# A change to a kernel

A Trainium2 kernel in Tile. Each change is traced through the code before it is run; then its result is given, and at the end why.

## The inputs

From the reference program:

~~~python
D_MODEL = 1024
BATCH = 1
SEQ = 512
DEPTH = 2
GRID_W = 64
CTX_LEN = 256
EPS = 1e-6
FOURIER_HEADS = 4
FOURIER_HEAD_DIM = D_MODEL // 8
FOURIER_WIDTH = FOURIER_HEADS * FOURIER_HEAD_DIM
HEAD_DIM = 64
N_Q_HEADS = (D_MODEL // 2) // HEAD_DIM
N_KV_HEADS = 2
GQA_GROUP = N_Q_HEADS // N_KV_HEADS
ATTN_WIDTH = N_Q_HEADS * HEAD_DIM
KV_WIDTH = N_KV_HEADS * HEAD_DIM
Q_END = FOURIER_WIDTH + ATTN_WIDTH
IN_WIDTH = Q_END + 2 * KV_WIDTH
MIX_WIDTH = FOURIER_WIDTH + ATTN_WIDTH
WINDOW = 128
BLOCK = 128
ROPE_THETA = 10000.0
POOL_WINDOWS = (2, 4, 8, 16)
POOL_GROUP = D_MODEL // len(POOL_WINDOWS)
FFN_HIDDEN = ((-(-8 * D_MODEL // 3)) + 255) // 256 * 256
N_EVEN = (DEPTH + 1) // 2
N_ODD = DEPTH // 2
kernel_name = "hybrid_fourier_window_pool_dit"
_drawn_inputs = setup_inputs
def setup_inputs(seed: int = 0) -> dict:
    key = jax.random.key(seed)
    ks = jax.random.split(key, 18)
    f32 = jnp.float32
    def nrm(k, shape, s=1.0):
        return s * jax.random.normal(k, shape, f32)
    return {
        'x': nrm(ks[0], (BATCH, SEQ, D_MODEL)),
        'c': nrm(ks[1], (BATCH, D_MODEL)),
        'ctx': nrm(ks[2], (BATCH, CTX_LEN, D_MODEL)),
        'c_ctx': nrm(ks[3], (D_MODEL,)),
        'ada_w': nrm(ks[4], (DEPTH, D_MODEL, 6 * D_MODEL), 0.5 * D_MODEL ** -0.5),
        'ada_b': nrm(ks[5], (DEPTH, 6 * D_MODEL), 0.02),
        'norm_mix_g': 1.0 + nrm(ks[6], (DEPTH, D_MODEL), 0.05),
        'norm_ffn_g': 1.0 + nrm(ks[7], (DEPTH, D_MODEL), 0.05),
        'mix_in_w': nrm(ks[8], (N_EVEN, D_MODEL, IN_WIDTH), D_MODEL ** -0.5),
        'mix_out_w': nrm(ks[9], (N_EVEN, MIX_WIDTH, D_MODEL), MIX_WIDTH ** -0.5),
        'attn_sink': nrm(ks[10], (N_EVEN, N_Q_HEADS), 0.5),
        'pool_w': nrm(ks[11], (N_ODD, len(POOL_WINDOWS), POOL_GROUP, POOL_GROUP), POOL_GROUP ** -0.5),
        'pool_scale': 1.0 + nrm(ks[12], (N_ODD, D_MODEL), 0.1),
        'ffn_w1': nrm(ks[13], (DEPTH, D_MODEL, FFN_HIDDEN), D_MODEL ** -0.5),
        'ffn_w3': nrm(ks[14], (DEPTH, D_MODEL, FFN_HIDDEN), D_MODEL ** -0.5),
        'ffn_w2': nrm(ks[15], (DEPTH, FFN_HIDDEN, D_MODEL), FFN_HIDDEN ** -0.5),
        'final_g': 1.0 + nrm(ks[16], (D_MODEL,), 0.05),
    }
def setup_inputs(seed=0):
    import zlib
    import numpy as np
    out = dict(_drawn_inputs(seed))
    spreads = {}
    factors = {'ctx': 3.798, 'norm_mix_g': 3.625, 'norm_ffn_g': 2.669, 'attn_sink': 8.0}
    for name, (base, spread) in spreads.items():
        noise = np.random.default_rng([zlib.crc32(name.encode()), seed]).standard_normal(out[name].shape)
        drawn = base * np.exp(spread * noise) if base else spread * noise
        out[name] = __import__('jax').numpy.asarray(drawn.astype(out[name].dtype))
    for name, factor in factors.items():
        out[name] = (out[name] * factor).astype(out[name].dtype)
    return out
~~~

## The kernel

This version passes the check below. Parts that the changes do not touch are left out, as marked.

~~~python
from contextlib import ExitStack
import concourse.bass as bass
import concourse.tile as tile
from concourse import mybir
from concourse.masks import make_identity
from concourse._compat import with_exitstack
F32 = mybir.dt.float32
F32R = mybir.dt.float32r
BF16 = mybir.dt.bfloat16
AF = mybir.ActivationFunctionType
ALU = mybir.AluOpType
AX = mybir.AxisListType
PSUM = bass.MemoryType.PSUM
P = 128
T = 512
L = 256
KT = 8
D = 1024
NHID = 22
GROUPS = [(0, 8), (8, 8), (16, 6)]
QUARTERED = (frozenset(range(6, NHID)), frozenset(range(4, NHID)))
NA = 16
EPS = 1e-6
WINS = (2, 4, 8, 16)
NEG = -1e38
@with_exitstack
def kernel_body(
    ctx: ExitStack,
# ... lines 29 to 50 left out
):
    nc = tc.nc
    cp = ctx.enter_context(tc.tile_pool(name="cp", bufs=1))
    wp_ = ctx.enter_context(tc.tile_pool(name="wp", bufs=3))
    pb = ctx.enter_context(tc.tile_pool(name="pb", bufs=2))
    mm = ctx.enter_context(tc.tile_pool(name="mm", bufs=3, space=PSUM))
    fl = ctx.enter_context(tc.tile_pool(name="fl", bufs=1, space=PSUM))
    wide = ExitStack()
    ss = wide.enter_context(tc.tile_pool(name="ss", bufs=2, space=PSUM))
    def act(out, in_, func=AF.Copy, **kw):
        return nc.scalar.activation(out=out, in_=in_, func=func, **kw)
    DVE, ACT, PE = mybir.EngineType.DVE, mybir.EngineType.Activation, mybir.EngineType.PE
    def last(engine):
        return next(q for q in reversed(nc.cur_bb.bb.instructions) if q.engine == engine)
    def pinned(engine, f, *a):
        with tc.issue_after(last(engine)):
            f(*a)
    def f32(ap):
        return ap.bitcast(F32)
    def big(name):
        return pb.tile([P, 4, T], F32R, tag="b8", bufs=4, name=name)
    def pick(pool, tag):
        return pb if tag == "tmp" else pool
    cond_sb = cp.tile([P, KT, 2], F32, name="cond_sb")
    nc.sync.dma_start(out=cond_sb, in_=cond)
    h = cp.tile([P, KT, T], F32, name="h")
    for i, j in ((0, 2), (2, 4), (4, 6), (6, 8)):
        nc.sync.dma_start(out=h[:, i:j, :], in_=xT[:, i:j, :])
    adaB_sb = cp.tile([P, 2, 48], F32, name="adaB_sb")
    g_sb = cp.tile([P, 6, KT], F32, name="g_sb")
    sink_sb = cp.tile([P, 8], F32, name="sink_sb")
    ones = cp.tile([P, P], F32, name="ones")
    nc.vector.memset(ones, 1.0)
    eps = cp.tile([P, 1], F32, name="eps")
    nc.vector.memset(eps, EPS)
    ident = cp.tile([P, P], F32, name="ident")
    make_identity(nc, ident)
    identb = cp.tile([P, P], BF16, name="identb")
    nc.vector.tensor_copy(identb, ident)
    mask_f = wp_.tile([P, 2, P], F32, tag="whi", bufs=3, name="mask_f")
# ... lines 91 to 95 left out
    mask = cp.tile([P, 2, P], BF16, name="mask")
    nc.vector.tensor_copy(mask, mask_f)
    nsink = cp.tile([P, 8], F32, name="nsink")
    condB = cp.tile([P, D], F32, name="condB")
    def raw_tile(n, name):
        return wp_.tile([P, n], F32, tag="raw", bufs=4, name=name)
    alt = {"pool": None}
    class Stream:
        def __init__(self, units, LD=4, LS=2):
            self.units, self.LD, self.LS, self.raw, self.ready, self.used = units, LD, LS, [], [], 0
            self.whole, self.slots = {i for i, u in enumerate(units) if len(u) > 2}, 0
        def load(self, n):
            while len(self.raw) < min(n, len(self.units)):
                src, m = self.units[len(self.raw)][:2]
                self.raw.append(raw_tile(m, "w_r"))
                nc.sync.dma_start(out=self.raw[-1], in_=src)
        def fill(self, used):
            while len(self.ready) < min(used + self.LS, len(self.units)):
                k = len(self.ready)
                if k in self.whole:
                    break
                self.load(k + 1)
                self.ready.append(self.split(self.raw[k]))
            self.load(used + self.LD)
        def split(self, src):
            n = src.shape[-1]
            hi, lo = self.slots_for(n)
            act(hi, src)
            nc.vector.tensor_tensor(lo, src, f32(hi), op=ALU.subtract)
            return hi, lo
        def slots_for(self, n):
            pool, t = (wp_, "") if alt["pool"] is None or self.slots % 2 == 0 else (alt["pool"], "2")
            self.slots += 1
            return [pool.tile([P, n], F32R, tag=w + t, bufs=3, name=m) for w, m in (("whi", "w_h"), ("wlo", "w_l"))]
        def take(self, n):
            k = len(self.ready)
            self.load(k + n)
            self.ready += [None] * n
            return self.raw[k:k + n]
        def skip(self, n):
            self.used += n
            self.load(self.used + self.LD)
        def get(self):
            self.used += 1
            self.fill(self.used)
            return self.ready[self.used - 1]
        def peek(self, n):
            self.load(self.used + n + 1)
            return self.raw[self.used + n]
    def passes(acc, w, m, start, stop, shared=False):
        (wh, wl), (mh, ml) = w, m
        nc.tensor.matmul(acc, wh, mh, start=start, stop=False, skip_group_check=shared)
        nc.tensor.matmul(acc, wl, mh, start=False, stop=False, skip_group_check=shared)
        nc.tensor.matmul(acc, wh, ml, start=False, stop=stop, skip_group_check=shared)
    def ada_load(src, alloc):
        units = []
        for u in range(4):
            units.append(alloc())
            nc.sync.dma_start(out=units[-1], in_=src[:, 2 * u:2 * u + 2, :].rearrange("p k c -> p (k c)"))
        return units
    def ada_cols(rows, ps2, nt, ncond):
        for t in range(nt):
            nc.tensor.transpose(ps2[:, t * P:(t + 1) * P], rows[:, t * P:(t + 1) * P], ident)
        red = cp.tile([P, nt, ncond], F32, tag=f"adared{nt}", bufs=2, name="red")
        v = ps2.rearrange("p (t g c) -> p t c g", t=nt, g=4, c=32)[:, :, 0:ncond, :]
        nc.vector.tensor_reduce(out=red, in_=v, op=ALU.add, axis=AX.X)
        return red
    ada = [cp.tile([P, 48], F32, name=f"ada{l}") for l in range(2)]
    class AdaCols:
        def __init__(self, blocks):
            self.tasks = [(l, t) for l, t0 in blocks for t in range(t0, t0 + 8)]
            self.raw, self.done, self.alone = [], 0, False
        def load(self, n):
            while len(self.raw) < min(n, len(self.tasks)):
                l, t = self.tasks[len(self.raw)]
                self.raw.append(pf.tile([P, 1024], F32, tag="adar", bufs=1, name="ada_r") if self.alone
                                else raw_tile(1024, "ada_r"))
                nc.sync.dma_start(out=self.raw[-1], in_=adaR[48 * l + t])
        def step(self, ahead=1):
            if self.done == len(self.tasks):
                return
            self.load(self.done + 1)
            (l, t), r = self.tasks[self.done], self.raw[self.done]
            nc.vector.scalar_tensor_tensor(out=r, in0=r, scalar=1.0, in1=condB, op0=ALU.mult, op1=ALU.mult,
                                           accum_out=ada[l][:, t:t + 1])
            self.done += 1
            if t % 8 == 7:
                c = slice(t - 7, t + 1)
                nc.vector.tensor_tensor(ada[l][:, c], ada[l][:, c], adaB_sb[:, l, c], op=ALU.add)
            self.load(self.done + ahead)
    class Norm:
        def __init__(self, pool, n, warm_at=1, sq=("tmp", 8, "tmp", 8), eng=None, direct=1, pool_at=()):
            self.pool_at = pool_at
            self.pool, self.n, self.warm_at, self.sq, self.eng = pool, n, warm_at, sq, eng
            self.nacc, self.parts = KT - direct, []
        def add(self, kt, src):
            sq, n = self.sq, self.n
            tag, bufs = sq[:2] if kt else sq[2:]
            s = pick(self.pool, tag).tile([P, n], F32, tag=tag, bufs=bufs, name="sq")
            if kt in self.pool_at:
                nc.gpsimd.tensor_tensor(s, src, src, op=ALU.mult)
            else:
                act(s, src, AF.Square)
            if kt == self.warm_at:
                warm = cp.tile([P, 1], F32, tag="warm", bufs=2, name="warm")
                act(warm, s[:, 0:1], AF.Sqrt)
            if kt == 0 or kt >= self.nacc:
                self.parts.append(s)
            else:
                (self.eng or nc.vector).tensor_tensor(self.parts[0], self.parts[0], s, op=ALU.add)
        def rstd_cols(self, ps=None):
            if ps is None:
                ps = mm.tile([P, 512], F32, tag="mm", name="nrm_ps")
            nb = self.n // P
            for m, src_ in enumerate(self.parts):
                for b in range(nb):
                    nc.tensor.matmul(ps[:, b:b + 1], src_[:, b * P:(b + 1) * P], ones[:, 0:1],
                                     start=(m == 0 and b == 0), stop=(m == len(self.parts) - 1 and b == nb - 1))
            std = cp.tile([P, nb], F32, tag="stdc", bufs=2, name="std")
            act(std, ps[:, 0:nb], AF.Sqrt, scale=1.0 / D, bias=eps)
            rs = cp.tile([P, nb], F32, tag="stdc", bufs=2, name="rs")
            nc.vector.reciprocal(out=rs, in_=std)
            return rs
        def rstd_short(self):
            rs = self.rstd_cols()
            bc = mm.tile([P, 512], F32, tag="mm", name="bc_ps")
            for b in range(self.n // P):
                nc.tensor.matmul(bc[:, b * P:(b + 1) * P], rs[:, b:b + 1].broadcast_to([P, P]), ident, start=True,
                                 stop=True)
            return bc
        def rstd(self, evac=False, banks=None):
            n, nb = self.n, self.n // P
            R = 32 * nb
            ps = banks[0] if banks else mm.tile([P, 512], F32, tag="mm", name="nrm_ps")
            for m, src_ in enumerate(self.parts):
                for b in range(nb):
                    nc.tensor.matmul(ps[32 * b:32 * b + 32, 0:P], ones[:, 0:32], src_[:, b * P:(b + 1) * P],
                                     start=(m == 0), stop=(m == len(self.parts) - 1), tile_position=(0, 32 * b))
            self.summed = last(PE)
            std = cp.tile([P, P], F32, tag="std", bufs=2, name="std")
            act(std[:R], ps[:R, 0:P], AF.Sqrt, scale=1.0 / D, bias=eps[:R])
            rs = cp.tile([P, P], F32, tag="std", bufs=2, name="rs")
            nc.vector.reciprocal(out=rs[:R], in_=std[:R])
            bc = banks[1] if banks else mm.tile([P, 512], F32, tag="mm", name="bc_ps")
# ... lines 240 to 244 left out
            rstd = self.pool.tile([P, n], F32, tag="Uh" if n == T else "gr", bufs=1, name="rstd")
            act(rstd, bc[:, :n])
            return rstd
    class Lead:
        def __init__(self, l, A, alloc, wb):
            self.l, self.A, self.alloc, self.hs = l, A, alloc, []
            self.wb = [wb[:, 0:P], wb[:, P:2 * P]]
        def shift(self, m, raw):
            for k in range(KT):
                b, r = ada[self.l][:, 24 + k:25 + k], raw[:, k * P:(k + 1) * P]
                if k == 0:
                    nc.vector.tensor_scalar_mul(self.wb[m], r, b)
                else:
                    nc.vector.scalar_tensor_tensor(out=self.wb[m], in0=r, scalar=b, in1=self.wb[m], op0=ALU.mult,
                                                   op1=ALU.add)
        def add(self, kt):
            hi, lo = self.alloc(kt, 0), self.alloc(kt, 1)
            scaled(h[:, kt, :], self.A[:, kt:kt + 1], hi, lo)
            self.hs.append((hi, lo))
        def product(self):
# ... lines 265 to 267 left out
            self.hp = ss.tile([P, 1024], F32, tag="s", name="h_ps")
# ... lines 269 to 273 left out
            ps = mm.tile([P, 512], F32, tag="mm", name="sh_ps")
            for m in range(2):
                nc.tensor.matmul(ps[:, m:m + 1], self.wb[m], ones[:, 0:1], start=True, stop=True)
            b = cp.tile([P, 2], F32, tag="lb", bufs=1, name="lb")
            act(b, ps[:, 0:2])
            self.b = b
        def result(self, rstd, sf):
            rb = sf("rb")
            act(rb, rstd)
            z1 = sf("z1")
            nc.vector.tensor_tensor(z1, self.hp[:, 0:512], rb, op=ALU.mult)
            si = sf("si")
            act(si, z1, AF.Silu, bias=self.b[:, 0:1])
            z3 = sf("z3")
            nc.vector.tensor_tensor(z3, self.hp[:, 512:1024], rb, op=ALU.mult)
            av = sf("av")
            nc.vector.scalar_tensor_tensor(out=av, in0=z3, scalar=self.b[:, 1:2], in1=si, op0=ALU.add, op1=ALU.mult)
            return av
    def scaled(h_, a, hi, lo):
        act(hi, h_, scale=a)
        nc.vector.scalar_tensor_tensor(out=lo, in0=h_, scalar=a, in1=f32(hi), op0=ALU.mult, op1=ALU.subtract)
    def norm_apply(pool, src, n, rstd, A, B, hi, lo, late=None, u=None):
        if u is None:
            u = pb.tile([P, n], F32, tag="tmp", bufs=8, name="nrm_u")
        nc.vector.scalar_tensor_tensor(out=u, in0=src, scalar=A, in1=rstd, op0=ALU.mult, op1=ALU.mult)
        act(hi, u, AF.Identity, bias=B)
        if late:
            late()
        def low():
            nc.vector.scalar_tensor_tensor(out=lo, in0=u, scalar=B, in1=f32(hi), op0=ALU.add, op1=ALU.subtract)
        if late is None:
            low()
        return low
    def scale_cols(l, t0, gi, name):
        a = cp.tile([P, KT], F32, name=name)
        nc.vector.scalar_tensor_tensor(out=a, in0=ada[l][:, t0:t0 + KT], scalar=1.0, in1=g_sb[:, gi, :],
                                       op0=ALU.add, op1=ALU.mult)
        return a
    def ffn_units(l):
        u = []
        for gi, (j0, nj) in enumerate(GROUPS):
            for j in range(j0, j0 + nj):
                whole = (True,) if j in QUARTERED[l] else ()
                u += [(w1[l, j], 1024) + whole, (w3[l, j], 1024) + whole]
            u += [(w2a[l, gi, dt] if gi < 2 else w2b[l, dt], nj * P) for dt in range(KT)]
        return u
    def wo_unit(dt, half):
        return wo[dt][:, half * 512:half * 512 + 512], 512
    ws = Stream([(wf[i], 1024) for i in range(4)] + [wo_unit(dt, half) for half in range(2) for dt in range(KT)]
                + ffn_units(0) + [(wp[0], 1024), (wp[1], 1024)] + ffn_units(1))
    with ExitStack() as es:
        pa = es.enter_context(tc.tile_pool(name="pa", bufs=1))
        pt = es.enter_context(tc.tile_pool(name="pt", bufs=2))
        def sl(name, n=512, dt=F32, tag="tmp", bufs=8):
            return pick(pt, tag).tile([P, n], dt, tag=tag, bufs=bufs, name=name)
        condS = sl("condS", n=256, tag="gr", bufs=1).rearrange("p (k c) -> p k c", k=KT)
        nc.vector.memset(condS, 0.0)
        act(condS[:, :, 0:2], cond_sb, AF.Silu)
        warm = cp.tile([P, 1], F32, tag="warm", bufs=2, name="warm")
        act(warm, condS[:, 0, 0:1], AF.Sqrt, scale=0.0)
        nx = Norm(pt, T, warm_at=None, direct=3, pool_at=(1, 4))
        for k in range(KT):
            nx.add(k, h[:, k, :])
        xn = []
        s1 = ss.tile([P, 1024], F32, tag="s", name="s_kv")
        s2 = ss.tile([P, 1024], F32, tag="s", name="s_cx")
# ... lines 340 to 342 left out
        XH, XL = [[big(n) for _ in range(2)] for n in ("XH", "XL")]
        perm_sb = pa.tile([P, P], F32, name="perm_sb")
# ... lines 345 to 347 left out
        def unit():
            nu[0] += 1
            return raw_tile(512, "ada_q") if nu[0] % 3 == 0 else sl("ada_q", tag="q", bufs=8)
        adau = []
        def ada_rows(units, ps, n):
            for u, r in enumerate(units):
                for k in range(2):
                    kt = 2 * u + k
                    g = kt % 4
                    nc.tensor.matmul(ps[32 * g:32 * g + 32, :], condS[:, kt, :], r[:, k * n:(k + 1) * n],
                                     start=(kt < 4), stop=(kt >= 4), tile_position=(0, 32 * g))
        def mod_rows(kt):
            ada_rows(adau[kt], misc[:, 0:256], 256)
            rows = sl("rows", n=256)
            act(rows, misc[:, 0:256])
            return rows
        def mod_cols(kt, rows):
            red = ada_cols(rows, misc[:, 256:512], 2, 2)
            m = cp.tile([P, 2, 2], F32, name=f"mcol{kt}")
            b = adaB_sb[:, 0, kt:kt + 9:8]
            nc.vector.tensor_tensor(m, red, b.unsqueeze(2).broadcast_to([P, 2, 2]), op=ALU.add)
            a = cp.tile([P, 2], F32, name=f"acol{kt}")
            nc.vector.tensor_scalar(a, m[:, 1, :], 1.0, g_sb[:, 0, kt:kt + 1], op0=ALU.add, op1=ALU.mult)
            mcols.append((a, m))
        wkv = []
        war = []
        def load_kt(kt):
            raw = sl("wa_r", n=774, tag="d3", bufs=8)[:, 0:768]
            adau.append(ada_load(adaP[kt], unit))
            if kt == 0:
                nc.sync.dma_start(out=adaB_sb, in_=adaB)
                nc.sync.dma_start(out=g_sb, in_=gains)
            nc.sync.dma_start(out=raw, in_=wa[kt])
            war.append(raw)
        wsp = []
        def split_w(kt):
            raw = war[kt]
            wh = wp_.tile([P, 512], F32R, tag="whi", bufs=3, name="wa_h")
            act(wh, raw[:, 0:512])
            wl = wp_.tile([P, 512], F32R, tag="wlo", bufs=3, name="wa_l")
            nc.vector.tensor_tensor(wl, raw[:, 0:512], f32(wh), op=ALU.subtract)
            if kt % 2 == 0:
                wkv.append([sl("wkv", n=640, dt=F32R, tag="p", bufs=10) for _ in range(2)])
            kh, kl = [t[:, (kt % 2) * 256:(kt % 2) * 256 + 256] for t in wkv[-1]]
            act(kh, raw[:, 512:768])
            nc.vector.tensor_tensor(kl, raw[:, 512:768], f32(kh), op=ALU.subtract)
            wsp.append((wh, wl, kh, kl))
        def prep_x(kt):
            a, m = mcols[kt]
            xh, xl = XH[kt // 4][:, kt % 4, :], XL[kt // 4][:, kt % 4, :]
            norm_apply(pt, h[:, kt, :], T, rstd_x, a[:, 0:1], m[:, 0, 0:1], xh, xl)
            xn.append((xh, xl))
        def project_x(kt, tiles):
            wh, wl, kh, kl = wsp[kt]
            for j in tiles:
                if j < 2:
                    w = (kh[:, j * P:(j + 1) * P], kl[:, j * P:(j + 1) * P])
                else:
                    w = (wh[:, (j - 2) * P:(j - 1) * P], wl[:, (j - 2) * P:(j - 1) * P])
                passes(accs[j], w, xn[kt], kt == 0, kt == KT - 1)
        cn = []
        def prep_ctx(kt):
            a, m = mcols[kt]
            c = sl("cn", dt=F32R, tag="gf"[kt % 2], bufs=(2, 4)[kt % 2])
            ch, cl = c[:, 0:L], c[:, L:2 * L]
            norm_apply(pt, ctx_v[kt], L, rstd_c, a[:, 1:2], m[:, 0, 1:2], ch, cl)
            cn.append((ch, cl))
        def project_ctx(kt):
            for j in range(2):
                c0 = (kt % 2) * 256 + j * P
                w = [t[:, c0:c0 + P] for t in wkv[kt // 2]]
                passes(s2[:, j * L:(j + 1) * L], w, cn[kt], kt == 0 and j == 0, kt == KT - 1 and j == 1)
        dh, dl = [], []
        def dft_constants():
            for c0, n in ((0, 772), (772, 774)):
                dr = raw_tile(n, "dft_r")
                nc.sync.dma_start(out=dr, in_=dft[:, c0:c0 + n])
                a = sl("dh", n=774, dt=F32R, tag="d3", bufs=8)
                act(a[:, :n], dr)
                b = sl("dl", n=774, dt=F32R, tag="d3", bufs=8)
                nc.vector.tensor_tensor(b[:, :n], dr, f32(a[:, :n]), op=ALU.subtract)
                dh.append(a)
                dl.append(b)
        acol = AdaCols([(0, 16), (0, 24), (0, 32)])
        for kt in range(3):
            load_kt(kt)
        r0 = last(ACT)
        with tc.issue_after(nx.summed):
            rows = mod_rows(0)
        mod_cols(0, rows)
        a0 = last(DVE)
        prep_x(0)
        with tc.issue_after(a0), tc.issue_after(r0):
# ... lines 441 to 443 left out
        accs += [mm.tile([P, 512], F32, tag="mm", name=f"q_ps{j}") for j in range(3)]
        accs.append(fl.tile([P, 512], F32, tag="fl", name="q_ps3"))
        rows = mod_rows(1)
        for kt in range(KT):
# ... lines 448 to 466 left out
            if kt == 5:
                ncx = Norm(pt, L, sq=("g", 2, "f", 4))
                for k in range(KT):
                    ncx.add(k, ctx_v[k])
# ... lines 471 to 479 left out
        KH = [sl(f"KH{i}", n=774, dt=F32R, tag="d3", bufs=8) for i in range(2)]
        KL = [sl(f"KL{i}", n=774, dt=F32R, tag="d3", bufs=8) for i in range(2)]
        QS = [sl(f"QS{i}", dt=F32R, tag="q", bufs=8) for i in range(8)]
        VS = pa.tile([P, 6, 2, 64], F32, name="VS")
        def take(src, sw):
            r0 = sl("r_0", n=640, tag="p", bufs=10)[:, 0:512]
            act(r0, src)
            return r0, sw
        def swap(r0, sw):
            nc.tensor.matmul(sw, perm_sb, r0, start=True, stop=True)
            t1 = sl("r_t1")
            nc.gpsimd.tensor_tensor(t1, r0, Ct, op=ALU.mult)
            return t1, sw
        def rot(t1, sw):
            t2 = sl("r_t2")
            nc.vector.tensor_tensor(t2, sw, St, op=ALU.mult)
            r = sl("r_r")
            nc.vector.tensor_tensor(r, t1, t2, op=ALU.add)
            return r
        def split_k(src, c0, n):
            for kv in range(2):
                a, b = slice(64 * kv, 64 * kv + 64), slice(64 - 64 * kv, 128 - 64 * kv)
                act(KH[kv][a, c0:c0 + n], src[a, :])
                nc.vector.tensor_tensor(KL[kv][a, c0:c0 + n], src[a, :], f32(KH[kv][a, c0:c0 + n]), op=ALU.subtract)
                act(KH[kv][b, c0:c0 + n], src[a, :])
                act(KL[kv][b, c0:c0 + n], f32(KL[kv][a, c0:c0 + n]))
        def split_q(j, r):
            for kv in range(2):
                a, b = slice(64 * kv, 64 * kv + 64), slice(64 - 64 * kv, 128 - 64 * kv)
                q = QS[4 * kv + j]
                act(q[a, :], r[a, :])
                nc.vector.tensor_tensor(q[b, :], r[a, :], f32(q[a, :]), op=ALU.subtract)
        def values(c, v, vp):
            n = v.shape[-1] // P
            for b in range(n):
                nc.tensor.transpose(vp[:, b * P:(b + 1) * P], v[:, b * P:(b + 1) * P], ident)
            act(VS[:, c:c + n, :, :].rearrange("p b k d -> p (b k d)"), vp)
# ... lines 517 to 536 left out
        def dcon(t, c0, n, rows=P):
            return (dh[t][:rows, c0:c0 + n], dl[t][:rows, c0:c0 + n])
        CD, SD = dcon(0, 0, P), dcon(0, P, P)
        CE = [dcon(0, 256 + 258 * i, 258) for i in range(2)]
        SO = [dcon(1, 258 * i, 258) for i in range(2)]
        RW = dcon(1, 516, 258, rows=2)
        us = []
        def fourier_in(i):
            w = ws.get()
            fp = fl.tile([P, 512], F32, tag="fl", name="f_ps")
            for kt in range(KT):
                s_ = slice(kt * P, (kt + 1) * P)
                passes(fp, (w[0][:, s_], w[1][:, s_]), xn[kt], kt == 0, kt == KT - 1)
                if kt == KT - 1:
                    us.append(sl("f_sb", tag="f", bufs=4))
                    act(us[-1], fp)
                yield
        def fourier_dft(i):
            f = us[i]
            U = sl("U", n=514, tag="ft", bufs=4)
# ... lines 557 to 565 left out
            gp = fl.tile([P, 512], F32, tag="fl", name="g_ps")
# ... lines 567 to 574 left out
            ep = fl.tile([P, 512], F32, tag="fl", name="e_ps")
# ... lines 576 to 587 left out
            op = fl.tile([P, 512], F32, tag="fl", name="o_ps")
# ... lines 589 to 597 left out
        def blocks(i):
            return [b for b in (i - 1, i, i + 1) if 0 <= b < 4]
        def scores(i, jp, s_, st):
# ... lines 601 to 606 left out
            sp = ss.tile([P, 1024], F32, tag="s", name="s_ps")
# ... lines 608 to 623 left out
        def recip(jp, nm, sm):
            d4 = sl("d4", n=4, tag="d4", bufs=2)
            nc.vector.tensor_tensor(d4.rearrange("p (k j) -> p k j", k=2), nm.rearrange("p (k j) -> p k j", k=2),
                                    sink_sb.rearrange("p (k j) -> p k j", k=2)[:, :, 2 * jp:2 * jp + 2], op=ALU.add)
            e4 = sl("e4", n=4, tag="e4", bufs=2)
            act(e4, d4, AF.Exp)
            s4 = sl("s4", n=4, tag="s4", bufs=2)
            nc.vector.tensor_tensor(s4, sm, e4, op=ALU.add)
            r4 = sl("r4", n=4, tag="r4", bufs=4)
            nc.vector.reciprocal(out=r4, in_=s4)
            return r4
        def attn_out(i, jp, st):
            kbs = blocks(i) + [4, 5]
            N = len(kbs)
            nm, sm, Ps = st
            def turn(n):
                tp = mm.tile([P, 512], F32, tag="mm", name="t_ps")
                for c in range(4):
                    nc.tensor.transpose(tp[:, c * P:(c + 1) * P], Ps[c][:, n * P:(n + 1) * P], ident)
                th = sl("th")
                act(th, tp)
                return th
            ops = mm.tile([P, 512], F32, tag="mm", name="pv_ps")
# ... lines 647 to 672 left out
        def mix_part(dt, half, mh, ml):
            w = ws.get()
            acc = (fl if half == 0 else mm).tile([P, 512], F32, tag="fl" if half == 0 else "mm", name="mo_ps")
            for k in range(4):
                s_ = slice(k * P, (k + 1) * P)
                passes(acc, (w[0][:, s_], w[1][:, s_]), (mh[:, k, :], ml[:, k, :]), k == 0, k == 3)
                if k == 3:
                    nc.vector.scalar_tensor_tensor(out=h[:, dt, :], in0=acc, scalar=ada[0][:, 16 + dt:17 + dt],
                                                   in1=h[:, dt, :], op0=ALU.mult, op1=ALU.add)
                yield
        def inputs():
            for n in range(4):
                yield from fourier_in(n)
        def dfts():
            for n in range(4):
                yield from fourier_dft(n)
        def mixes():
            for dt in range(KT):
                yield from mix_part(dt, 0, YH, YL)
        f_in, f_dft, f_mix = inputs(), dfts(), mixes()
        def run(gen, n):
            for _ in range(n):
                next(gen, None)
        def stats():
            return sl("nm", n=4, tag="nm", bufs=4), sl("sm", n=4, tag="sm", bufs=4), [None] * 4
        run(f_in, 4)
        kc = s2[:, 0:256]
# ... lines 700 to 705 left out
        vp = ss.tile([P, 1024], F32, tag="s", name="v_ps")
# ... lines 707 to 711 left out
        for s_ in range(4):
# ... lines 713 to 715 left out
                split_q(1, rot(*q1))
            if s_ == 1:
                q3 = swap(q3[0], mm.tile([P, 512], F32, tag="mm", name="sw_ps"))
            if s_ > 1:
                split_q(s_, rot(*(q2, q3)[s_ - 2]))
            run(f_in, 3)
        ADA, DFT, MIX = (2, 2, 2, 2, 4, 4, 4, 4), (0, 5, 5, 6, 0, 0, 0, 0), (0, 0, 0, 0, 9, 9, 8, 6)
        def fill(u, n, N):
            def due(c):
                return c[u] * (n + 1) // N - c[u] * n // N
            if u == 0:
                run(f_in, 2)
            run(f_dft, due(DFT))
            run(f_mix, due(MIX))
            for _ in range(due(ADA)):
                pinned(DVE, acol.step)
        for u, (i, jp) in enumerate(units):
            out = attn_out(i, jp, st)
            if u < 7:
                st = stats()
            for n in range(len(blocks(i)) + 2):
                if u < 7 and n < 4:
                    scores(*units[u + 1], n, st)
                next(out)
                fill(u, n, len(blocks(i)) + 2)
            if u == 0:
                run(f_in, 32)
                YH, YL, OH, OL = [big(n) for n in ("YH", "YL", "OH", "OL")]
            for _ in out:
                pass
        run(f_mix, 32)
        while acol.done < len(acol.tasks):
            acol.step()
        nrm = Norm(pt, T, eng=nc.gpsimd, direct=2)
        Af = scale_cols(0, 32, 2, "Af0")
        lead = Lead(0, Af, lambda kt, m: sl("hA", n=(512, 640)[m], dt=F32R, tag="qp"[m], bufs=(8, 10)[m])[:, 0:512],
                    sl("wb", tag="g", bufs=2))
        for dt in range(KT):
            for _ in mix_part(dt, 1, OH, OL):
                pass
            nrm.add(dt, h[:, dt, :])
            lead.add(dt)
        rstd = nrm.rstd()
        lead.product()
    pf = ctx.enter_context(tc.tile_pool(name="pf", bufs=2))
    stage = ExitStack()
    pq = bh = bl = None
    alt["pool"] = pf
    def sf(name, n=512, dt=F32, tag="tmp", bufs=8):
        return pick(pf, tag).tile([P, n], dt, tag=tag, bufs=bufs, name=name)
    acol1 = AdaCols([(0, 40)] + [(1, 8 * k) for k in range(6)])
    class Quarters:
        def __init__(self, pool, l, hn, us):
            self.pool, self.hn, self.us = pool, hn, us
            self.B = ada[l][:, 24:32]
            self.dB = cp.tile([P, 4], F32, name="dB")
            nc.vector.tensor_tensor(self.dB, self.B[:, 4:8], self.B[:, 0:4], op=ALU.subtract)
            self.t, self.f, self.ahead, self.work = {}, {}, [], []
        def pieces(self):
            for n in (3, 1, 2, 4):
                f = self.f[n] = self.pool.tile([P, 4, 256], F32, tag="s", bufs=2, name="t_f")
                for k in range(4):
                    ua, ub, o = self.us[k], self.us[k + 4], f[:, k, :]
                    if n == 1:
                        nc.vector.tensor_tensor(o, ua[:, 256:512], ua[:, 0:256], op=ALU.subtract)
                    else:
                        src = ub[:, 0:256] if n == 4 else ub[:, 256:512]
                        other = ua[:, 256:512] if n == 3 else self.f[n // 2][:, k, :]
                        sc = self.dB[:, k:k + 1] if n == 3 else self.B[:, 4 + k:5 + k]
                        nc.vector.scalar_tensor_tensor(out=o, in0=src, scalar=sc, in1=other, op0=ALU.add,
                                                       op1=ALU.subtract)
                hi = self.pool.tile([P, 4, 256], F32R, tag="t", bufs=8, name="t_h")
                act(hi, f)
                lo = self.pool.tile([P, 4, 256], F32R, tag="t", bufs=8, name="t_l")
# ... lines 790 to 792 left out
        def low(self, hi, lo, src, dram):
            act(hi, src)
            act(lo, f32(hi), scale=-1.0)
            nc.gpsimd.dma_start(out=lo, in_=dram, accum_op=ALU.add)
            return hi, lo
        def prepare(self):
            d1, d3 = [u[0] for u in ws.units[len(ws.ready):len(ws.ready) + 2]]
            r1, r3 = ws.take(2)
            n = dict(a1=self.low(*ws.slots_for(1024), r1, d1))
            self.ahead.append(n)
            yield
            s12 = self.pool.tile([P, 1024], F32, tag="s", bufs=2, name="s_f")
# ... lines 805 to 808 left out
            s34 = self.pool.tile([P, 1024], F32, tag="s", bufs=2, name="s_f")
            nc.vector.tensor_tensor(s34[:, 0:512], r1[:, 0:512], r3[:, 0:512], op=ALU.subtract)
            nc.vector.tensor_tensor(s34[:, 512:1024], r1[:, 512:1024], s12[:, 512:1024], op=ALU.subtract)
            hi, lo = [self.pool.tile([P, 512], F32R, tag="a22" + t, bufs=2, name="w_" + t) for t in "hl"]
            n["a22"] = self.low(hi, lo, r3[:, 512:1024], d3[:, 512:1024])
            n["s34"] = ws.split(s34)
            yield
        def step(self, i):
            if i == 0:
                self.work.append(self.prepare())
            next(self.work[0])
            if i == 2:
                self.work.pop(0)
        def moving(self, n, k):
            if n[0] == "t":
                return [x[:, k, :] for x in self.t[int(n[1])]]
            kt, c = k + (4 if n[1] == "2" else 0), slice(0, 256) if n[2] == "1" else slice(256, 512)
            return [x[:, c] for x in self.hn[kt]]
        def product(self, acc, w, c0, m, start=False):
            for k in range(4):
                s_ = slice(c0 + k * P, c0 + k * P + P)
                passes(acc, [x[:, s_] for x in w], self.moving(m, k), start and k == 0, k == 3, True)
        def run(self, left):
            w = self.ahead.pop(0)
            ws.skip(2)
            r = [self.ps.tile([P, 256], F32, tag=f"q{q}", bufs=1, name="h_ps") for q in range(4)]
            x, y, si, c = sf("x"), sf("y"), sf("si"), sf("c_q")
            q0, q1 = slice(0, 256), slice(256, 512)
            self.product(r[0], w["a1"], 0, "b11", start=True)
            act(x[:, q0], r[0])
            if left > 0:
                self.step(1)
            else:
                ws.fill(ws.used)
            self.product(r[2], w["s12"], 0, "t1", start=True)
            self.product(r[1], w["s12"], 512, "t2", start=True)
            nc.vector.tensor_tensor(x[:, q1], x[:, q0], r[1], op=ALU.add)
            nc.vector.tensor_tensor(y[:, q0], x[:, q1], r[2], op=ALU.add)
            self.product(r[0], w["a1"], 512, "b21")
            act(si[:, q0], r[0], AF.Silu)
            self.product(r[3], w["s34"], 0, "t3", start=True)
            nc.vector.tensor_tensor(c[:, q1], y[:, q0], r[3], op=ALU.add)
            if left > 0:
                self.step(2)
            if left > 1:
                self.step(0)
            self.product(r[2], w["s34"], 512, "b22")
            nc.vector.tensor_tensor(y[:, q1], x[:, q1], r[2], op=ALU.add)
            act(si[:, q1], y[:, q1], AF.Silu)
            self.product(r[3], w["a22"], 0, "t4")
            nc.vector.tensor_tensor(c[:, q0], x[:, q1], r[3], op=ALU.add)
            av = sf("av")
            nc.vector.tensor_tensor(av, si, c, op=ALU.mult)
            return av
    def ffn(l, rstd, A, lead, each=None, then=None):
        nonlocal ss
        phase = ExitStack()
        pool = phase.enter_context(tc.tile_pool(name="pt8", bufs=1, reuse_waits="tile"))
        nrm = Norm(pf, T)
        hn, late, us = [], [], []
        quartered = sorted(QUARTERED[l])
        for kt in range(KT):
            if kt % 4 == 0:
                HH, HL = big("hnh"), big("hnl")
            hh, hl = HH[:, kt % 4, :], HL[:, kt % 4, :]
            us.append(sf("nrm_u", tag="a", bufs=NA) if quartered else None)
            late.append(norm_apply(pf, h[:, kt, :], T, rstd, A[:, kt:kt + 1], ada[l][:, 24 + kt:25 + kt], hh, hl,
                                   late[-1] if late else (lambda: None), us[-1]))
            hn.append((hh, hl))
        late[-1]()
        if quartered:
            quarters = Quarters(pool, l, hn, us)
            pieces = quarters.pieces()
        order, narrow = ExitStack(), ExitStack()
        if quartered:
            order.enter_context(tc.manual_schedule(engines={PE}))
        for gi, (j0, nj) in enumerate(GROUPS):
            a = []
            for j in range(j0, j0 + nj):
                if j == 0:
                    av = lead.result(rstd, sf)
                elif j in quartered:
                    if j == quartered[0]:
                        wide.close()
                        quarters.ps = narrow.enter_context(tc.tile_pool(name="sq", bufs=1, space=PSUM,
                                                                        reuse_waits="tile"))
                    av = quarters.run(j0 + nj - 1 - j)
                else:
                    wA, wB = ws.get(), ws.get()
                    hp = ss.tile([P, 1024], F32, tag="s", name="h_ps")
                    for kt in range(KT):
                        s_ = slice(kt * P, (kt + 1) * P)
                        for m, w in enumerate((wA, wB)):
                            passes(hp[:, m * 512:(m + 1) * 512], (w[0][:, s_], w[1][:, s_]), hn[kt], kt == 0,
                                   kt == KT - 1)
                    si = sf("si")
                    act(si, hp[:, 0:512], AF.Silu)
                    av = sf("av")
                    nc.vector.tensor_tensor(av, si, hp[:, 512:1024], op=ALU.mult)
                ah, al = sf("ah", dt=F32R, tag="a", bufs=NA), sf("al", dt=F32R, tag="a", bufs=NA)
                act(ah, av)
                nc.vector.tensor_tensor(al, av, f32(ah), op=ALU.subtract)
                a.append((ah, al))
                if quartered and j < quartered[0]:
                    for _ in range((0, 1, 2, 1, 0, 0)[j]):
                        next(pieces)
                    if j + 1 == quartered[0]:
                        for i in (0, 1, 2, 0):
                            quarters.step(i)
                if l == 0 and j > 0:
                    acol1.alone = j + 1 >= quartered[0]
                    for _ in range(2 if 2 < j < quartered[0] else 1):
                        acol1.step()
            if gi == len(GROUPS) - 1:
                phase.close()
                if then:
                    then()
            for dt in range(KT):
                wh, wl = ws.get()
                if j0 + nj in quartered and dt >= KT - 3:
                    for i in ((0,), (1,), (2, 0))[dt - KT + 3]:
                        quarters.step(i)
                acc = mm.tile([P, 512], F32, tag="mm", name="w2_ps")
                for j in range(nj):
                    s_ = slice(j * P, (j + 1) * P)
                    passes(acc, (wh[:, s_], wl[:, s_]), a[j], j == 0, j == nj - 1)
                nc.vector.scalar_tensor_tensor(out=h[:, dt, :], in0=acc, scalar=ada[l][:, 40 + dt:41 + dt],
                                               in1=h[:, dt, :], op0=ALU.mult, op1=ALU.add)
                if l == 0 and gi < 2:
                    for n in range(2):
                        acol1.alone = n == 1 or dt == KT - 1
                        acol1.step()
                if gi == len(GROUPS) - 1:
                    nrm.add(dt, h[:, dt, :])
                    if each:
                        each(dt)
        order.close()
        if quartered:
            narrow.close()
            ss = wide.enter_context(tc.tile_pool(name="ss", bufs=2, space=PSUM, reuse_waits="tile"))
        return nrm
    xs, A1, PX = [], [], []
    def pool_stage():
        nonlocal pq, bh, bl
        pq = stage.enter_context(tc.tile_pool(name="pq", bufs=1, reuse_waits="tile"))
        bh = pq.tile([P, 4, 536], F32R, tag="bh", bufs=1, name="bh")
        bl = pq.tile([P, 4, 40], F32R, tag="bl", bufs=1, name="bl")
    def pool_band_load(g):
        br = raw_tile(536, "band_r")
        nc.sync.dma_start(out=br, in_=band[:, 536 * g:536 * g + 536])
        act(bh[:, g, :], br)
        for c, o in ((0, 0), (8, 384)):
            nc.vector.tensor_tensor(bl[:, g, c:c + 8], br[:, o:o + 8], f32(bh[:, g, o:o + 8]), op=ALU.subtract)
    pw, shift = [], []
    def pool_shift(u):
        raw = ws.peek(2)
        w = sf("wsh")
        for q in range(2):
            s_ = w[:, q * 256:q * 256 + 256]
            for k in range(2):
                kt = 4 * u + 2 * q + k
                b, r = ada[1][:, kt:kt + 1], raw[:, q * 512 + k * 256:q * 512 + k * 256 + 256]
                if k == 0:
                    nc.vector.tensor_scalar_mul(s_, r, b)
                else:
                    nc.vector.scalar_tensor_tensor(out=s_, in0=r, scalar=b, in1=s_, op0=ALU.mult, op1=ALU.add)
        shift.append(w)
    def pool_in(kt):
        if kt == 0:
            A1.append(scale_cols(1, 8, 1, "Am1"))
        if kt % 4 == 0:
            PX.append((big("pxh"), big("pxl")))
        xs.append([t[:, kt % 4, :] for t in PX[-1]])
        scaled(h[:, kt, :], A1[0][:, kt:kt + 1], *xs[-1])
        if kt < 4:
            pool_band_load(kt)
        if kt in (5, 6):
            pool_shift(kt - 5)
    nrm = ffn(0, rstd, Af, lead, pool_in, pool_stage)
    rs_c = nrm.rstd_cols()
    G1 = cp.tile([P, KT], F32, name="G1")
    nc.vector.tensor_tensor(G1, ada[1][:, 16:24], g_sb[:, 5, :], op=ALU.mult)
    nrm = Norm(pq, T, sq=("sq", 4, "sqa", 1), eng=nc.gpsimd, direct=4)
    spans = ((0, 0, 256, 0, 0, 0), (3, 256, 512, 136, 504, 8), (1, 120, 264, 392, 0, 0), (2, 248, 392, 392, 0, 0))
    def pool_z(g):
# ... lines 994 to 996 left out
        zp = ss.tile([P, 1024], F32, tag="s", name="z_ps")
        zs = []
        for half in range(2):
# ... lines 1000 to 1006 left out
            zh, zl = [pq.tile([P, 512], F32R, tag="z", bufs=10, name=n) for n in ("zh", "zl")]
            z = sf("z")
            for b in range(2 * half, 2 * half + 2):
                c = slice((b % 2) * 256, (b % 2) * 256 + 256)
# ... lines 1011 to 1017 left out
    def pool_band(g, zs):
        for t in range(2):
            dt = 2 * g + t
            acc = mm.tile([P, 512], F32, tag="mm", name="pl_ps")
# ... lines 1022 to 1034 left out
    for u in range(2):
        ps = mm.tile([P, 512], F32, tag="mm", name="wsh_ps")
        nc.tensor.matmul(ps, ones, shift[u], start=True, stop=True)
        shift[u] = pq.tile([P, 512], F32, tag="shift", bufs=2, name="shift")
# ... lines 1039 to 1058 left out
    def kt_major(a):
        return c_(a.reshape(-1, P, a.shape[-1]).transpose(1, 0, 2))
    def unit(a):
        k, m = a.shape
        return c_(a.reshape(k // P, P, m // P, P).transpose(2, 1, 0, 3)).reshape(m // P, P, k)
    def cols(a):
        return c_(a.reshape(-1, P).T)
# ... lines 1066 to 1121 left out
def kernel(**inputs):
# ... lines 1123 to 1130 left out
    for name, a in host.items():
        arrays[f"in_{name}_dram"] = a
        args.append(nc.dram_tensor(f"in_{name}_dram", a.shape, _mybir.dt.from_np(a.dtype), kind="ExternalInput").ap())
    args.append(nc.dram_tensor("out_0_dram", (KT, P, T), _mybir.dt.from_np(_np.dtype("float32")),
# ... lines 1135 to 1141 left out
~~~

## The check

Each version is built for the chip and then run in the instruction-level simulator with its race detector on. The run must end, and the outputs must be finite and agree with the reference within bounds. A version can fail by a data race, a semaphore race, a deadlock, NaN or inf, wrong values, a read of memory that it has not written, or a refusal by the build. The simulator fills memory that was never written with NaN and refuses most reads of bytes that still belong to an earlier tile. Tile gives a tile its slot at its first write; tiles of one tag take their slots in the order in which the code first writes them, while other ready work may be reordered; a deadlock over slots is found when the kernel is built.

## Change 1, to the kernel above

~~~diff
--- before.py
+++ after.py
@@ -19,6 +19,7 @@
 NHID = 22
 GROUPS = [(0, 8), (8, 8), (16, 6)]
 QUARTERED = (frozenset(range(6, NHID)), frozenset(range(4, NHID)))
+COLUMNS = ((2, 3, 4, 5, 9, 11, 13, 17, 19), (1, 2, 3, 4, 5, 6, 7))
 NA = 16
 EPS = 1e-6
 WINS = (2, 4, 8, 16)
@@ -69,8 +70,6 @@
         return ap.bitcast(F32)
     def big(name):
         return pb.tile([P, 4, T], F32R, tag="b8", bufs=4, name=name)
-    def pick(pool, tag):
-        return pb if tag == "tmp" else pool
     cond_sb = cp.tile([P, KT, 2], F32, name="cond_sb")
     nc.sync.dma_start(out=cond_sb, in_=cond)
     h = cp.tile([P, KT, T], F32, name="h")
@@ -123,10 +122,6 @@
             act(hi, src)
             nc.vector.tensor_tensor(lo, src, f32(hi), op=ALU.subtract)
             return hi, lo
-        def slots_for(self, n):
-            pool, t = (wp_, "") if alt["pool"] is None or self.slots % 2 == 0 else (alt["pool"], "2")
-            self.slots += 1
-            return [pool.tile([P, n], F32R, tag=w + t, bufs=3, name=m) for w, m in (("whi", "w_h"), ("wlo", "w_l"))]
         def take(self, n):
             k = len(self.ready)
             self.load(k + n)
@@ -142,6 +137,10 @@
         def peek(self, n):
             self.load(self.used + n + 1)
             return self.raw[self.used + n]
+        def slots_for(self, n):
+            pool, t = (wp_, "") if alt["pool"] is None or self.slots % 2 == 0 else (alt["pool"], "2")
+            self.slots += 1
+            return [pool.tile([P, n], F32R, tag=w + t, bufs=3, name=m) for w, m in (("whi", "w_h"), ("wlo", "w_l"))]
     def passes(acc, w, m, start, stop, shared=False):
         (wh, wl), (mh, ml) = w, m
         nc.tensor.matmul(acc, wh, mh, start=start, stop=False, skip_group_check=shared)
@@ -164,14 +163,13 @@
     class AdaCols:
         def __init__(self, blocks):
             self.tasks = [(l, t) for l, t0 in blocks for t in range(t0, t0 + 8)]
-            self.raw, self.done, self.alone = [], 0, False
+            self.raw, self.done, self.ahead, self.room = [], 0, 1, [lambda: raw_tile(1024, "ada_r")]
         def load(self, n):
             while len(self.raw) < min(n, len(self.tasks)):
                 l, t = self.tasks[len(self.raw)]
-                self.raw.append(pf.tile([P, 1024], F32, tag="adar", bufs=1, name="ada_r") if self.alone
-                                else raw_tile(1024, "ada_r"))
+                self.raw.append(self.room[len(self.raw) % len(self.room)]())
                 nc.sync.dma_start(out=self.raw[-1], in_=adaR[48 * l + t])
-        def step(self, ahead=1):
+        def step(self):
             if self.done == len(self.tasks):
                 return
             self.load(self.done + 1)
@@ -182,7 +180,7 @@
             if t % 8 == 7:
                 c = slice(t - 7, t + 1)
                 nc.vector.tensor_tensor(ada[l][:, c], ada[l][:, c], adaB_sb[:, l, c], op=ALU.add)
-            self.load(self.done + ahead)
+            self.load(self.done + self.ahead)
     class Norm:
         def __init__(self, pool, n, warm_at=1, sq=("tmp", 8, "tmp", 8), eng=None, direct=1, pool_at=()):
             self.pool_at = pool_at
@@ -191,7 +189,7 @@
         def add(self, kt, src):
             sq, n = self.sq, self.n
             tag, bufs = sq[:2] if kt else sq[2:]
-            s = pick(self.pool, tag).tile([P, n], F32, tag=tag, bufs=bufs, name="sq")
+            s = self.pool.tile([P, n], F32, tag=tag, bufs=bufs, name="sq")
             if kt in self.pool_at:
                 nc.gpsimd.tensor_tensor(s, src, src, op=ALU.mult)
             else:
@@ -294,7 +292,7 @@
         nc.vector.scalar_tensor_tensor(out=lo, in0=h_, scalar=a, in1=f32(hi), op0=ALU.mult, op1=ALU.subtract)
     def norm_apply(pool, src, n, rstd, A, B, hi, lo, late=None, u=None):
         if u is None:
-            u = pb.tile([P, n], F32, tag="tmp", bufs=8, name="nrm_u")
+            u = pool.tile([P, n], F32, tag="tmp", bufs=8, name="nrm_u")
         nc.vector.scalar_tensor_tensor(out=u, in0=src, scalar=A, in1=rstd, op0=ALU.mult, op1=ALU.mult)
         act(hi, u, AF.Identity, bias=B)
         if late:
@@ -325,7 +323,7 @@
         pa = es.enter_context(tc.tile_pool(name="pa", bufs=1))
         pt = es.enter_context(tc.tile_pool(name="pt", bufs=2))
         def sl(name, n=512, dt=F32, tag="tmp", bufs=8):
-            return pick(pt, tag).tile([P, n], dt, tag=tag, bufs=bufs, name=name)
+            return pt.tile([P, n], dt, tag=tag, bufs=bufs, name=name)
         condS = sl("condS", n=256, tag="gr", bufs=1).rearrange("p (k c) -> p k c", k=KT)
         nc.vector.memset(condS, 0.0)
         act(condS[:, :, 0:2], cond_sb, AF.Silu)
@@ -428,7 +426,7 @@
                 nc.vector.tensor_tensor(b[:, :n], dr, f32(a[:, :n]), op=ALU.subtract)
                 dh.append(a)
                 dl.append(b)
-        acol = AdaCols([(0, 16), (0, 24), (0, 32)])
+        acol = AdaCols([(0, 8 * k) for k in range(2, 6)])
         for kt in range(3):
             load_kt(kt)
         r0 = last(ACT)
@@ -719,7 +717,7 @@
             if s_ > 1:
                 split_q(s_, rot(*(q2, q3)[s_ - 2]))
             run(f_in, 3)
-        ADA, DFT, MIX = (2, 2, 2, 2, 4, 4, 4, 4), (0, 5, 5, 6, 0, 0, 0, 0), (0, 0, 0, 0, 9, 9, 8, 6)
+        ADA, DFT, MIX = (3, 5, 5, 5, 4, 4, 3, 3), (0, 5, 5, 6, 0, 0, 0, 0), (0, 0, 0, 0, 9, 9, 8, 6)
         def fill(u, n, N):
             def due(c):
                 return c[u] * (n + 1) // N - c[u] * n // N
@@ -761,9 +759,12 @@
     stage = ExitStack()
     pq = bh = bl = None
     alt["pool"] = pf
-    def sf(name, n=512, dt=F32, tag="tmp", bufs=8):
-        return pick(pf, tag).tile([P, n], dt, tag=tag, bufs=bufs, name=name)
-    acol1 = AdaCols([(0, 40)] + [(1, 8 * k) for k in range(6)])
+    def sf(name, n=512, dt=F32, tag="tmp", bufs=6):
+        return pf.tile([P, n], dt, tag=tag, bufs=bufs, name=name)
+    def ada_home():
+        return pf.tile([P, 1024], F32, tag="adar", bufs=2, name="ada_r")
+    acol1 = AdaCols([(1, 8 * k) for k in range(6)])
+    acol1.room, acol1.ahead = [ada_home], 2
     class Quarters:
         def __init__(self, pool, l, hn, us):
             self.pool, self.hn, self.us = pool, hn, us
@@ -864,7 +865,7 @@
         nonlocal ss
         phase = ExitStack()
         pool = phase.enter_context(tc.tile_pool(name="pt8", bufs=1, reuse_waits="tile"))
-        nrm = Norm(pf, T)
+        nrm = Norm(pf, T, sq=("tmp", 6, "tmp", 6))
         hn, late, us = [], [], []
         quartered = sorted(QUARTERED[l])
         for kt in range(KT):
@@ -915,10 +916,8 @@
                     if j + 1 == quartered[0]:
                         for i in (0, 1, 2, 0):
                             quarters.step(i)
-                if l == 0 and j > 0:
-                    acol1.alone = j + 1 >= quartered[0]
-                    for _ in range(2 if 2 < j < quartered[0] else 1):
-                        acol1.step()
+                if j in COLUMNS[l]:
+                    pinned(DVE, acol1.step)
             if gi == len(GROUPS) - 1:
                 phase.close()
                 if then:
@@ -934,10 +933,12 @@
                     passes(acc, (wh[:, s_], wl[:, s_]), a[j], j == 0, j == nj - 1)
                 nc.vector.scalar_tensor_tensor(out=h[:, dt, :], in0=acc, scalar=ada[l][:, 40 + dt:41 + dt],
                                                in1=h[:, dt, :], op0=ALU.mult, op1=ALU.add)
-                if l == 0 and gi < 2:
-                    for n in range(2):
-                        acol1.alone = n == 1 or dt == KT - 1
-                        acol1.step()
+                if l == 0:
+                    early = gi < 2 and dt < KT - 3
+                    acol1.room = [ada_home] + early * [lambda: pool.tile([P, 1024], F32, tag="s", bufs=2, name="ada_r")]
+                    acol1.ahead = 2 + early
+                    for _ in range(2 if early else gi < 2 or dt < 6):
+                        pinned(DVE, acol1.step)
                 if gi == len(GROUPS) - 1:
                     nrm.add(dt, h[:, dt, :])
                     if each:
~~~

### Trace

1. The diff, in order:
 - `COLUMNS` is added, with 9 entries for layer 0 and 7 for layer 1.
 - `pick` goes. Tag "tmp" moves from `pb` (8 x 2 KiB) into `pt` (8) and `pf` (6).
 - `slots_for` only moves within the class.
 - `AdaCols` loses `alone` and gains `room` and `ahead`.
 - `Norm.add`, `norm_apply` and `sl` use their own pool.
 - `acol` grows from 24 to 32 tasks, and `ADA` changes.
 - `sf` takes bufs=6. `ada_home` uses `pf` tag "adar" with 2 buffers.
 - `acol1` has 48 tasks instead of 56.
 - `Norm(pf, T)` in `ffn` gets ("tmp", 6).
 - The steps in `ffn` are now pinned to DVE. Some loads go to `pool` tag "s".

2. Are all columns of layer 0 computed in time? `range(2, 6)` gives bases 16, 24, 32, 40. The new `ADA` sums to 3+5+5+5+4+4+3+3 = 32, which equals the tasks. The first `f_mix` trip is at u=4, when 18 tasks are done, so columns 16..23 and their bias add (at t=23) are complete. `scale_cols(0, 32, ...)` follows `while acol.done < len(acol.tasks)`. Columns 40..47, formerly in `acol1`, are now finished before `ffn(0)` reads them as gates. This is closed by that while loop.

3. Are all columns of layer 1 computed in time?
 - The j loop of layer 0 gives 9 steps: 4 in group 0, 3 in group 1 (9, 11, 13), 2 in group 2 (17, 19).
 - `range(2 if early else gi < 2 or dt < 6)` gives 5x2+3 = 13 for gi=0, 13 for gi=1, and 6 for gi=2. `range(True)` is one trip.
 - The total is 9+13+13+6 = 41.
 - At gi=2, dt=0, 35 tasks are done before `each(0)` reads columns 8..15. `pool_shift` reads 0..7, and `G1` reads 16..23.
 - After `ffn(0)`, columns 0..40 exist, and 24..39 have had their bias. Only 40..47 lack it.
 - `ffn(1)` steps at j=1..7 and ends with task 47 and the bias add. The first use of `ada[1][:, 40+dt]` is the w2 loop after j=7.
 The count is exactly 48.

4. Does the two-way `room` run out of slots in group 0? Before dt=0, done=4 and raw indices 0..5 are loaded, all in "adar".
 - dt=0, first step: raw 4 is consumed and `load(8)` runs. Raw 6 goes to adar in the slot of 4, and raw 7 goes to "s".
 - Second step: raw 5 is consumed. Raw 8 goes to adar in the slot of 5.
 - dt=1: raw 6 is consumed and raw 9 goes to "s". Raw 7 is consumed and raw 10 takes the slot of 6.
 - In general raw n is loaded when n-3 is already consumed, and its slot came from n-4.
 - dt=4 ends with done=14 and 14 (adar), 15 (s), 16 (adar) outstanding.
 No load waits for a later step.

5. Does "s" collide with `prepare`? Its two slots also serve `s_f` and `t_f`.
 - dt=5: `quarters.step(0)` touches no "s" in the printed lines. Task 14 is consumed, and `load(17)` adds nothing.
 - dt=6: `quarters.step(1)` writes `s12`. One "s" slot is held by raw 15, and that of raw 13 is free. Then task 15 is consumed, and raw 17 takes an adar slot.
 - dt=7: `quarters.step(2)` writes `s34`. The slot of 15 was released at dt=6. Then task 16 is consumed and raw 18 loaded.
 Lines of `prepare` are left out between the allocations of `s12` and `s34`. The printed `yield` count (three `next` calls, one exhausting nothing) puts a yield in lines 805 to 808, so `s34` belongs to step 2.

6. Group 1: j=9, 11, 13 bring done to 20 and raws to 0..21. At dt=0, raw 22 (even) goes to adar in the slot of 20, and raw 23 goes to "s". The parity is as in group 0. At dt=4 done=30, with 31 in "s". At dt=6 `s12` has a free slot and 31 is consumed before dt=7. In group 2 `early` is false, so the lambda on the closed `pool` is not in `room`. Raws 41 and 42 cross into `ffn(1)` in adar, both slots full. At j=1 task 41 is consumed before raw 43 is loaded.

7. Can `pinned` close a cycle? It adds an edge from the last DVE instruction already traced, so it points forward only. The DMA of `load` is on SP and takes no edge. The column product waits for its DMA, whose slot, where it is in "adar", is unused or was freed by an earlier step. The PE manual order is not touched.

8. Are six "tmp" slots enough in `pf`?
 - `Quarters.run` writes x, y, si, c, av: five.
 - `Lead.result` writes rb, z1, si, z3, av: five.
 - At the last w2 group the held tiles are `parts[0]`, two `wsh` and the last square: four, with transient squares besides. The old count, 8 squares plus 2 `wsh` over 8 slots, shows that freed slots are reused.
 All fit.
 Mixed buffer counts on one tag: `norm_apply` keeps bufs=8, but its calls in `ffn` pass `us[-1]`, since both `QUARTERED` sets are non-empty. Its other printed calls use `pt`, where `sl` also says 8.

9. Space: during attention `pb` loses 16 KiB and `pt` gains 16 KiB, net 0. During the FFN `pb` loses 16 KiB, and `pf` gains 6x2 = 12 KiB and one more 4 KiB "adar" buffer, net 0 bytes. "s" already holds 4 KiB tiles.

10. Lifetime over the pool change: `rstd`, from `nrm.rstd()` without `evac`, is the `bc_ps` tile in `mm`, and it is read in `ffn(0)` after `es` closes. A tile's release depends on all its accessors, so no stale read arises. `mm` is in PSUM and `pf` is not, so no `pf` tile can be laid over it. `us` was already a `pf` tile written from `rstd`. The new such tile is `rb` in `pf` "tmp", and offsets shift with the moved tags. The printed lines do not give addresses, but for `rb` against `rstd` none is needed.

11. Raw slots in attention: the stream keeps LD-LS = 2 unsplit, and `acol` adds one ahead, within 4. More steps per unit do not raise that. In the FFN the ada loads leave "raw", which lowers pressure.

12. Weighing: counts, first uses and slot orders agree. The riskiest new access is raw 15 (and 31) in "s" beside `s12` and `s34`, closed by the `acol1.step` of dt=6 coming before `quarters.step(2)` of dt=7. The forecast is a pass.

Verdict before the run: it passes the check (chance of passing: 73 in 100).

### Result

The version passed the check.

## Why change 1 passed

A near version read memory that it had not written, or went out of bounds:

~~~text
RuntimeError: Attempt to read data for sbuf tensor ada1_107 (id: 20) accessed memory that's uninitialized
~~~

From that version to this one:

~~~diff
--- before.py
+++ after.py
@@ -20,5 +20,5 @@
 GROUPS = [(0, 8), (8, 8), (16, 6)]
 QUARTERED = (frozenset(range(6, NHID)), frozenset(range(4, NHID)))
-COLUMNS = ((2, 3, 4, 5, 9, 11, 13, 17, 19), (1, 2, 3, 4, 5, 6, 7, 9))
+COLUMNS = ((2, 3, 4, 5, 9, 11, 13, 17, 19), (1, 2, 3, 4, 5, 6, 7))
 NA = 16
 EPS = 1e-6
@@ -938,5 +938,5 @@
                     acol1.room = [ada_home] + early * [lambda: pool.tile([P, 1024], F32, tag="s", bufs=2, name="ada_r")]
                     acol1.ahead = 2 + early
-                    for _ in range(2 if early else gi < 2 or dt < 5):
+                    for _ in range(2 if early else gi < 2 or dt < 6):
                         pinned(DVE, acol1.step)
                 if gi == len(GROUPS) - 1:
~~~

The tightest place is the count of layer 1 column tasks. `acol1 = AdaCols([(1, 8 * k) for k in range(6)])` holds 48 tasks, and nothing drains the rest before use. The bias of a block is added only at `t % 8 == 7`.

Layer 0 runs 9 steps from `COLUMNS[0]`, then 13, 13 and 6 from the three w2 loops: 41. The seven entries of `COLUMNS[1]` bring the total to 48 at j=7. `GROUPS[0]` is `(0, 8)`, so the w2 loop that reads `ada[l][:, 40 + dt:41 + dt]` comes right after j=7. Column 47 and the bias of 40..47 are then written.

The near version had `dt < 5`, so 40 tasks in layer 0. It also had `(1, 2, 3, 4, 5, 6, 7, 9)`. Only 47 tasks were done by j=7; task 47 waited for j=9. At dt=7 of the first group column 47 had no earlier write, which fits the message naming `ada1_107` as uninitialized. Columns 40..46 would have been read without their bias there.

The rule comes from the message and the check: a read like this one, a scalar operand on VectorE, needs an earlier write. `dt < 6` moves one task into layer 0, so seven entries suffice. Nothing about the chip's timing follows from this pass.

The trace in hindsight. The forecast was right. Step 3 decided it: 9+13+13+6 = 41, plus 7 makes 48 before the first w2 read of layer 1. That is the margin the near version missed by one task.

Step 3 has one false number: "35 tasks are done before `each(0)`". 35 are done on entering dt=0 of the last group; one step runs before `each(dt)`, so it is 36. Nothing depends on it.

Step 12 calls raw 15 beside `s12` and `s34` the riskiest access; the evidence points to the task count instead. Step 5 rested partly on left-out lines of `prepare`, with a sound inference from the `next` calls.

To carry over. When column tasks are redistributed over loop steps with no final drain, count the steps done before the first read of each block, including the bias add that comes only with the block's last task.
